# A change to a kernel

A Trainium2 kernel in raw Bass for eight cores. Each change is traced through the code before it is run; then its result is given, and at the end why.

## The inputs

From the reference program:

~~~python
D_MODEL = 1024
BATCH = 2
SEQ = 8192
DEPTH = 2
D_MIX = D_MODEL
HEAD_DIM = 64
N_HEADS = 8
N_KV_HEADS = 2
Q_PER_KV = N_HEADS // N_KV_HEADS
D_ATTN = N_HEADS * HEAD_DIM
D_KV = N_KV_HEADS * HEAD_DIM
WINDOW = 128
BLOCK = 128
N_GM_GROUPS = 8
GM_GROUP_DIM = 64
D_GM = N_GM_GROUPS * GM_GROUP_DIM
CHUNK = 128
D_IN = D_ATTN + 2 * D_KV + D_ATTN + 3 * D_GM
EPS = 1e-6
NEG_INF = -1e30
def setup_inputs(seed: int = 0) -> dict:
    key = jax.random.key(seed)
    ks = jax.random.split(key, 12)
    f32 = jnp.float32
    x = jax.random.normal(ks[0], (BATCH, SEQ, D_MODEL), f32)
    c = jax.random.normal(ks[1], (BATCH, D_MODEL), f32)
    w_ada = jax.random.normal(ks[2], (DEPTH, D_MODEL, 3 * D_MODEL), f32) * D_MODEL ** -0.5
    b_ada = jax.random.normal(ks[3], (DEPTH, 3 * D_MODEL), f32) * 0.02
    norm_gain = 1.0 + 0.01 * jax.random.normal(ks[4], (DEPTH, D_MODEL), f32)
    w_in = jax.random.normal(ks[5], (DEPTH, D_MODEL, D_IN), f32) * D_MODEL ** -0.5
    q_gain = 1.0 + 0.01 * jax.random.normal(ks[6], (DEPTH, HEAD_DIM), f32)
    k_gain = 1.0 + 0.01 * jax.random.normal(ks[7], (DEPTH, HEAD_DIM), f32)
    sink = jax.random.normal(ks[8], (DEPTH, N_HEADS), f32) * 0.5
    w_s = jax.random.normal(ks[9], (DEPTH, N_GM_GROUPS, CHUNK, CHUNK), f32) * (0.5 * CHUNK ** -0.5)
    b_s = 1.0 + 0.01 * jax.random.normal(ks[10], (DEPTH, N_GM_GROUPS, CHUNK), f32)
    w_out = jax.random.normal(ks[11], (DEPTH, D_MIX, D_MODEL), f32) * D_MIX ** -0.5
    return {"x": x, "c": c, "w_ada": w_ada, "b_ada": b_ada, "norm_gain": norm_gain,
            "w_in": w_in, "q_gain": q_gain, "k_gain": k_gain, "sink": sink,
            "w_s": w_s, "b_s": b_s, "w_out": w_out}
~~~

## The kernel

This version passes the check below. Parts that the changes do not touch are left out, as marked.

~~~python
import contextlib
import numpy as np
import ml_dtypes
import concourse.bass as bass
import concourse.mybir as mybir
from concourse.bass_utils import run_bass_kernel_spmd
F32 = mybir.dt.float32
BF16 = mybir.dt.bfloat16
AF = mybir.ActivationFunctionType
ALU = mybir.AluOpType
AX = mybir.AxisListType
D = 1024
SEQ = 8192
NCORES = 8
DEPTH = 2
D_IN = 2816
OWN = 16
NB = OWN + 4
NPAIR = 17
NCOL = 88
EPS = 1e-6
FAR = 262144.0
SECS = {"ga": (0, 512), "gg": (512, 512), "u": (1024, 512), "kv": (1536, 256), "vg": (1792, 512), "q": (2304, 512)}
class Queue:
    def __init__(self, h):
        self.h = h
        self.passed = {}
    def wait_ge(self, sem, value):
        if self.passed.get(sem, 0) < value:
            self.h.wait_ge(sem, value)
            self.passed[sem] = value
class Unit:
    def __init__(self, u, blocks, before):
        self.u, self.blocks, self.before = u, blocks, before
        self.n = len(blocks)
        self.w = self.n * 128
        self.upto = before + self.n
        self.mixed = blocks[0][0] != blocks[-1][0]
        self.layer = blocks[0][0]
        self.pair = None
        self.xslot = None
class Pair:
    def __init__(self, g, unit):
        self.g, self.unit = g, unit
        self.l = unit.layer
        self.b = [blk[1] for blk in unit.blocks]
def plan():
# ... lines 48 to 52 left out
    for n in units:
        if n.n == 2 and not n.mixed:
            n.pair = Pair(len(pairs), n)
            pairs.append(n.pair)
    slot = 0
    for n in units:
        if n.u not in (0, 10):
            n.xslot = slot % 4
            slot += 1
    return units, pairs
def _bc_last(ap, n):
    return bass.AP(tensor=ap.tensor, offset=ap.offset, ap=[list(x) for x in ap.ap] + [[0, n]])
def build_program():
    nc = bass.Bass("TRN2", target_bir_lowering=False)
    es = contextlib.ExitStack()
    def dram(name, shape, dt, kind):
        return nc.dram_tensor(name, list(shape), dt, kind=kind).ap()
    IN = "ExternalInput"
# ... lines 71 to 84 left out
    def sb(name, shape, dt):
        return es.enter_context(nc.sbuf_tensor("sb_" + name, list(shape), dt))
    def sem(name):
        return es.enter_context(nc.semaphore(name))
# ... lines 89 to 92 left out
    WA = sb("WA", [128, 8 * 2816], BF16)
    WB = sb("WB", [128, 8 * 768], BF16)
# ... lines 95 to 123 left out
    PT = [sb(f"PT{i}", [128, 512], BF16) for i in range(6)]
# ... lines 125 to 135 left out
    ps = [es.enter_context(nc.psum_tensor(f"ps{i}", [128, 512], F32)) for i in range(8)]
# ... lines 137 to 172 left out
    s_xsq, s_ml, s_ms, s_xr, s_tr, s_ht = (sem("s_" + n) for n in ("xsq", "ml", "ms", "xr", "tr", "ht"))
# ... lines 174 to 183 left out
    d_tr = sem("d_tr")
# ... lines 185 to 191 left out
    def norm_at(g):
        return {6: [9, 10], 7: [11], 8: [12, 13]}.get(g, [g + 3] if g < 6 else [g + 5] if g < 16 else [])
    def turn_at(g):
        us = {8: [11, 12]}.get(g, [g + 3] if g < 8 else [g + 4] if g < 16 else [])
        return [units[u] for u in us]
    def kv_at(g):
        us = {0: [], 8: [10, 11]}.get(g, [g + 2] if g < 8 else [g + 3])
        return [units[u] for u in us if u < len(units)]
    def at_step(g):
        p = [pairs[i] if 0 <= i < NPAIR else None for i in (g - 1, g, g + 1)]
        return p[0], p[1], p[2] if g else None
    def pe_turns(n):
        return sum(2 for m in units[:n.u + 1] if m.u not in by_dma)
    def turned(n):
        if n.u in by_dma:
            return d_tr, sum(16 * m.n for m in units[:n.u + 1] if m.u in by_dma)
        return s_tr, pe_turns(n)
    def kslot(n, i):
        return (n.u % 4) * 2 + i
    def kplace(n, i):
        return slice((n.u % 3) * 256 + i * 128, (n.u % 3) * 256 + (i + 1) * 128)
    def keys(p, i, r):
        return place[p.l, p.b[i] + r - 1]
    def done_with(n):
        return sum(p.unit.u <= n.u - 3 for p in pairs)
    def scored(n):
        return max([12 * p.g + (i * 2 + kv) * 3 + r + 1 for p in pairs for i in range(2) for kv in range(2)
                    for r in range(3) if keys(p, i, r)[0].u == n.u - 3], default=0)
    def nth_x(n):
        return sum(m.xslot == n.xslot and m.u not in early for m in units[:n.u + 1])
    def x_buf(n, i):
        if n.xslot is None:
            nth = {(0, 0): 1, (10, 0): 2, (10, 1): 3}[n.u, i]
            return xh, d_xh, 16 * nth
        if n.u in early:
            return xres[n.xslot][i], d_xe[n.u - 2][i], 16
        return xres[n.xslot][i], d_x[n.xslot][i], 16 * nth_x(n)
    def stored(n, i):
        return d_st[n.xslot][i], 16 * sum(m.xslot == n.xslot and m.pair is not None for m in units[:n.u + 1])
    def after(n):
        return next((m for m in units[n.u + 1:] if m.xslot == n.xslot), None)
    bA, bB, bC, bD = 0, 7, 1, 2
    def ada1_part(g, k):
        return (g - 2) * 2 + k if 2 <= g <= 4 else None
    def tensor_program():
        pe = Queue(nc.tensor)
        drained = [None] * 8
        def bank(i):
            if drained[i]:
                pe.wait_ge(*drained[i])
            return ps[i]
        def ada0():
# ... lines 244 to 247 left out
            for kc in range(8):
                pe.wait_ge(d_ada0[kc], 16)
                for dc in range(16):
                    m = nc.tensor.matmul(pada[:, dc:dc + 1], lhsT=ada0_st[kc][:, dc * 128:(dc + 1) * 128],
                                         rhs=cond_bf[:, kc:kc + 1], start=False, stop=(kc == 7 and dc == 15),
                                         skip_group_check=True)
            m.then_inc(s_ada0, 1)
            drained[0] = (s_adad, 1)
        def gate0(hf, bk):
            pe.wait_ge(s_condbc, 1)
            pg = bank(bk)
            for kc in range(8):
                pe.wait_ge(d_gate0[kc // 6], 16)
                m = nc.tensor.matmul(pg[:], lhsT=condbc[:, kc, :], rhs=gate0_st[kc][:, hf * 512:(hf + 1) * 512],
                                     start=(kc == 0), stop=(kc == 7))
            m.then_inc(s_g0, 1)
            drained[bk] = (s_adad, 2 + hf)
# ... lines 265 to 285 left out
        def turn(n, hf, bk):
            tb = bank(bk).bitcast(BF16)
            for c in range(4):
                for i in range(n.n):
                    pe.wait_ge(s_xr, n.before + i + 1)
                    m = nc.tensor.transpose(tb[:, c * 256 + i * 128:c * 256 + (i + 1) * 128],
                                            xr[i][:, (4 * hf + c) * 128:(4 * hf + c + 1) * 128], identb)
            m.then_inc(s_tr, 1)
            drained[bk] = (s_ht, 2 * n.u + hf + 1)
        def k_proj(n, bk):
            H = hT[n.u % 3]
            pk = bank(bk)
            parts = [(i, i + 1) for i in range(2)] if n.mixed else [(0, n.n)]
            for i0, i1 in parts:
                W = woff[n.blocks[i0][0], "kv"]
# ... lines 301 to 307 left out
        def k_norm(n, bk):
            pe.wait_ge(s_ksq, n.u + 1)
            nc.tensor.matmul(ps[bk][:, 256:256 + n.w], lhsT=BD, rhs=ksq[:, 0:n.w], start=True, stop=True
                             ).then_inc(s_kss, 1)
        def v_proj(n, bk):
            H = hT[n.u % 3]
            pv = bank(bk)
            for i in range(n.n):
                W = woff[n.blocks[i][0], "kv"]
                for kc in range(8):
                    m = nc.tensor.matmul(pv[:, i * 128:(i + 1) * 128], lhsT=H[:, kc, i * 128:(i + 1) * 128],
                                         rhs=W[:, kc, 128:256], start=(kc == 0), stop=(kc == 7))
            m.then_inc(s_vv, 1)
            drained[bk] = (s_va, n.u + 1)
        def project(p, sec, jp, bk, signal, freed):
            H = hT[p.unit.u % 3]
            W = woff[p.l, sec]
# ... lines 325 to 334 left out
        def vgm(p, i, bk):
            H = hT[p.unit.u % 3]
            W = woff[p.l, "vg"]
            pe.wait_ge(d_w["vg"], 16 * (p.l + 1))
            o = bank(bk)
            for kc in range(8):
                m = nc.tensor.matmul(o[:], lhsT=H[:, kc, i * 128:(i + 1) * 128], rhs=W[:, kc, :],
                                     start=(kc == 0), stop=(kc == 7))
            m.then_inc(s_vg, 1)
            drained[bk] = (s_vn, 2 * p.g + i + 1)
        def gmlp(p, i, bk):
            o = bank(bk)
            pe.wait_ge(d_wst[p.l], 16)
            pe.wait_ge(s_rb, DEPTH)
            nc.tensor.matmul(o[:], lhsT=Lb, rhs=Rb[:, p.l], start=True, stop=False, skip_group_check=True)
            pe.wait_ge(s_vn, 2 * p.g + i + 1)
            for gr in range(8):
                h = slice(64 * (gr % 2), 64 * (gr % 2) + 64)
                m = nc.tensor.matmul(o[h, (gr // 2) * 128:(gr // 2 + 1) * 128], lhsT=vn[i][:, gr * 64:(gr + 1) * 64],
                                     rhs=WsT[:, p.l, gr, :], start=False, stop=(gr == 7), skip_group_check=True)
            m.then_inc(s_gm, 1)
            drained[bk] = (s_ygm, 2 * p.g + i + 1)
        def q_norm(p, jp, bk):
            qss = bank(bk)
            pe.wait_ge(s_qsq, 2 * p.g + jp + 1)
            nc.tensor.matmul(qss[:], lhsT=BD, rhs=qsq[jp][:], start=True, stop=True).then_inc(s_qss, 1)
            drained[bk] = (s_tql, 2 * p.g + jp + 1)
# ... lines 362 to 392 left out
        def out(p, i, hf, bk):
            if p is None:
                return
            o = bank(bk)
            for c in range(8):
                pe.wait_ge(d_wo[hf], 16 * (p.l + 1))
                if c < 4:
                    pe.wait_ge(s_ya, 2 * p.g + i + 1)
                    y = yTa[i][:, c, :]
                else:
                    pe.wait_ge(s_ygm, 2 * p.g + i + 1)
                    y = yTm[:, c - 4, i * 128:(i + 1) * 128]
                m = nc.tensor.matmul(o[:], lhsT=y, rhs=Wout[:, hf, c, :],
                                     start=(c == 0), stop=(c == 7))
            m.then_inc(s_out, 1)
            drained[bk] = (s_oa, 4 * p.g + 2 * i + hf + 1)
        def step(g):
            prev, a, b = at_step(g)
            turns, kvs = turn_at(g), kv_at(g)
            score(a, 0, 0, 0)
            score(a, 0, 0, 1)
            project(a, "ga", 0, bA, s_ga, s_sg)
            project(a, "ga", 1, bB, s_ga, s_sg)
            project(a, "gg", 0, bC, s_gg, s_sgg)
            score(a, 0, 0, 2)
            project(a, "gg", 1, bD, s_gg, s_sgg)
            project(a, "u", 0, bA, s_u, s_ug)
            score(a, 0, 1, 0)
            out(prev, 1, 0, bB)
            k_proj(kvs[0], bC)
            ada1(g, 0, bA)
            weigh(a, 0, 0)
            vgm(a, 0, bD)
            score(a, 0, 1, 1)
            k_norm(kvs[0], bC)
            score(a, 0, 1, 2)
            out(prev, 1, 1, bA)
            if b:
                project(b, "q", 0, bB, s_q, s_qn)
            score(a, 1, 0, 0)
            weigh(a, 0, 1)
            v_proj(kvs[0], bC)
            project(a, "u", 1, bD, s_u, s_ug)
            gmlp(a, 0, bA)
            if b:
                q_norm(b, 0, bC)
            score(a, 1, 0, 1)
            score(a, 1, 0, 2)
            vgm(a, 1, bD)
            if b:
                project(b, "q", 1, bA, s_q, s_qn)
            ada1(g, 1, bC)
            score(a, 1, 1, 0)
            if turns and turns[-1].u not in by_dma:
                turn(turns[-1], 0, bC)
            score(a, 1, 1, 1)
            out(a, 0, 0, bB)
            score(a, 1, 1, 2)
            if b:
                q_norm(b, 1, bC)
            weigh(a, 1, 0)
            out(a, 0, 1, bD)
            if turns and turns[-1].u not in by_dma:
                turn(turns[-1], 1, bC)
            weigh(a, 1, 1)
            gmlp(a, 1, bB)
# ... lines 459 to 540 left out
            score(a, 0, 0, 2)
            vgm(a, 0, bC)
            score(a, 0, 1, 0)
            out(prev, 1, 0, bA)
            score(a, 0, 1, 1)
            weigh(a, 0, 0)
            k_proj(kvs[0], bB)
            score(a, 0, 1, 2)
            project(a, "u", 0, bD, s_u, s_ug)
            k_norm(kvs[0], bB)
            weigh(a, 0, 1)
            score(a, 1, 0, 0)
            score(a, 1, 0, 1)
            v_proj(kvs[0], bA)
            project(a, "u", 1, bD, s_u, s_ug)
            score(a, 1, 0, 2)
            gmlp(a, 0, bB)
            vgm(a, 1, bA)
            score(a, 1, 1, 0)
            out(prev, 1, 1, bC)
            score(a, 1, 1, 1)
            score(a, 1, 1, 2)
            weigh(a, 1, 0)
            weigh(a, 1, 1)
            out(a, 0, 0, bD)
            out(a, 0, 1, bB)
            gmlp(a, 1, bC)
            out(a, 1, 0, bA)
            out(a, 1, 1, bD)
        def eighth(g):
            prev, a, b = at_step(g)
            turns, kvs = turn_at(g), kv_at(g)
            score(a, 0, 0, 0)
            score(a, 0, 0, 1)
            project(a, "gg", 0, bA, s_gg, s_sgg)
            score(a, 0, 0, 2)
            project(a, "ga", 0, bB, s_ga, s_sg)
            project(a, "u", 0, bC, s_u, s_ug)
            project(a, "ga", 1, bD, s_ga, s_sg)
            project(a, "gg", 1, bA, s_gg, s_sgg)
            out(prev, 1, 0, bB)
            turn(turns[0], 0, bC)
            k_proj(kvs[0], bA)
            score(a, 0, 1, 0)
            weigh(a, 0, 0)
            score(a, 0, 1, 1)
            k_norm(kvs[0], bA)
            turn(turns[0], 1, bD)
            score(a, 0, 1, 2)
            out(prev, 1, 1, bB)
            score(a, 1, 0, 0)
            vgm(a, 0, bC)
            k_proj(kvs[1], bD)
            project(b, "q", 0, bA, s_q, s_qn)
            project(a, "u", 1, bB, s_u, s_ug)
            k_norm(kvs[1], bD)
            v_proj(kvs[0], bC)
            q_norm(b, 0, bB)
            weigh(a, 0, 1)
            score(a, 1, 0, 1)
            v_proj(kvs[1], bD)
            gmlp(a, 0, bB)
            vgm(a, 1, bC)
            score(a, 1, 0, 2)
            project(b, "q", 1, bA, s_q, s_qn)
            score(a, 1, 1, 0)
            turn(turns[-1], 0, bD)
            score(a, 1, 1, 1)
            weigh(a, 1, 0)
            out(a, 0, 0, bB)
            score(a, 1, 1, 2)
            q_norm(b, 1, bD)
            out(a, 0, 1, bC)
            turn(turns[-1], 1, bD)
            gmlp(a, 1, bB)
            weigh(a, 1, 1)
        pe.wait_ge(d_mats, 16)
        turn(units[0], 0, 1)
        turn(units[0], 1, 2)
        turn(units[1], 0, 7)
        turn(units[1], 1, 3)
        ada0()
        k_proj(units[0], 0)
        v_proj(units[0], 1)
        k_proj(units[1], 2)
        v_proj(units[1], 7)
        k_norm(units[0], 0)
        turn(units[2], 0, 5)
        turn(units[2], 1, 6)
        k_norm(units[1], 2)
        project(pairs[0], "q", 0, 3, s_q, s_qn)
        project(pairs[0], "q", 1, 4, s_q, s_qn)
        q_norm(pairs[0], 0, 1)
        k_proj(units[2], 0)
        q_norm(pairs[0], 1, 7)
        v_proj(units[2], 2)
        project(pairs[1], "q", 0, 5, s_q, s_qn)
        k_norm(units[2], 0)
        project(pairs[1], "q", 1, 6, s_q, s_qn)
        q_norm(pairs[1], 0, 1)
        q_norm(pairs[1], 1, 7)
        first(pairs[0], units[3])
        second(1)
        for g in range(2, 8):
            step(g)
        eighth(8)
        for g in range(9, NPAIR - 1):
            step(g)
        last(NPAIR - 1)
    def scalar_program():
        ac = Queue(nc.scalar)
        def square(gi):
            k = gi % 2
            if gi >= 2:
                ac.wait_ge(s_ml, gi - 1)
            for j, (n, i) in enumerate(groups[gi]):
                x, s, v = x_buf(n, i)
                ac.wait_ge(s, v)
                for m in units[max(n.u - 2, 0):n.u]:
                    ac.wait_ge(*turned(m))
                nc.scalar.activation(out=xr[i][:], in_=x[:], func=AF.Square, accum_out=ssb[k][:, j:j + 1]
                                     ).then_inc(s_xsq, 1)
        def scale(gi):
            k = gi % 2
            w = len(groups[gi])
            n, i = groups[gi][-1]
            ac.wait_ge(s_xsq, n.before + i + 1)
            ac.wait_ge(s_eps, 1)
            if gi >= 2:
                pn, pi = groups[gi - 2][-1]
                ac.wait_ge(s_xr, pn.before + pi + 1)
            nc.scalar.activation(out=msb[k][:, 0:w], in_=ssb[k][:, 0:w], func=AF.Ln, bias=eps_col[:, 0:1],
                                 scale=1.0 / D).then_inc(s_ml, 1)
            ac.wait_ge(s_ml, gi + 1)
            nc.scalar.activation(out=msb[k][:, 0:w], in_=msb[k][:, 0:w], func=AF.Exp, scale=-0.5).then_inc(s_ms, 1)
        def gate_attn(p, jp, bk):
            ac.wait_ge(s_ga, 2 * p.g + jp + 1)
            if p.g >= 2:
                ac.wait_ge(s_t, 2 * (p.g - 2) + 2)
            nc.scalar.activation(out=sg[p.g % 2][:, 2 * jp:2 * jp + 2, :],
                                 in_=ps[bk].rearrange("p (a b) -> p a b", a=2), func=AF.Silu).then_inc(s_sg, 1)
        def gate_gmlp(p, jp, bk):
            ac.wait_ge(s_gg, 2 * p.g + jp + 1)
            ac.wait_ge(s_ug, 2 * p.g)
            nc.scalar.activation(out=sgg[:, 2 * jp:2 * jp + 2, :], in_=ps[bk].rearrange("p (a b) -> p a b", a=2),
                                 func=AF.Silu).then_inc(s_sgg, 1)
        def k_square(n, bk):
            ac.wait_ge(s_pk, n.u + 1)
            ac.wait_ge(s_kss, n.u)
            nc.scalar.activation(out=ksq[:, 0:n.w], in_=ps[bk][:, 0:n.w], func=AF.Square).then_inc(s_ksq, 1)
        def k_scale(n, bk):
            ac.wait_ge(s_kss, n.u + 1)
            ac.wait_ge(s_kn, n.u)
            nc.scalar.activation(out=tk[:, 0:n.w], in_=ps[bk][:, 256:256 + n.w], func=AF.Ln, bias=eps_col[:, 0:1],
                                 scale=1.0 / 64).then_inc(s_tkl, 1)
            ac.wait_ge(s_tkl, n.u + 1)
            nc.scalar.activation(out=tk[:, 0:n.w], in_=tk[:, 0:n.w], func=AF.Exp, scale=-0.5).then_inc(s_tk, 1)
        def v_square(p, i, bk):
            n = 2 * p.g + i + 1
            ac.wait_ge(s_vg, n)
            ac.wait_ge(s_vred, n - 1)
            nc.scalar.activation(out=vsq[:], in_=ps[bk][:], func=AF.Square).then_inc(s_vsq, 1)
        def v_scale(p, i):
            n = 2 * p.g + i + 1
            ac.wait_ge(s_vred, n)
            nc.scalar.activation(out=ssv[i][:], in_=ssv[i][:], func=AF.Ln, bias=eps_col[:, 0:1],
                                 scale=1.0 / 64).then_inc(s_svl, 1)
            ac.wait_ge(s_svl, n)
            nc.scalar.activation(out=ssv[i][:], in_=ssv[i][:], func=AF.Exp, scale=-0.5).then_inc(s_sv, 1)
        def q_square(p, jp, bk):
            ac.wait_ge(s_q, 2 * p.g + jp + 1)
            ac.wait_ge(s_qss, 2 * p.g + jp - 1)
            nc.scalar.activation(out=qsq[jp][:], in_=ps[bk][:], func=AF.Square).then_inc(s_qsq, 1)
        def q_scale(p, jp, bk):
            n = 2 * p.g + jp + 1
            ac.wait_ge(s_qss, n)
            ac.wait_ge(s_far, 1)
            ac.wait_ge(s_qn, n - 2)
            nc.scalar.activation(out=tq[jp][:], in_=ps[bk][:], func=AF.Ln, bias=eps_col[:, 0:1],
                                 scale=1.0 / 64).then_inc(s_tql, 1)
            ac.wait_ge(s_tql, n)
            nc.scalar.activation(out=tq[jp][:], in_=tq[jp][:], func=AF.Exp, scale=-0.5).then_inc(s_tq, 1)
        def prob(p, i, kv, r):
            if p is None:
                return
            t = (i * 2 + kv) * 3 + r
            ac.wait_ge(s_sc, 12 * p.g + t + 1)
            ac.wait_ge(s_pv, 4 * p.g + 2 * i + kv - 1)
            nc.scalar.activation(out=PT[kv * 3 + r][:], in_=ps[3 + t % 2][:], func=AF.Exp).then_inc(s_pt, 1)
        def invert(p, i):
            if p is None:
                return
            n = 2 * p.g + i + 1
            ac.wait_ge(s_dd, 2 * n)
            nc.scalar.activation(out=rden[:], in_=rden[:], func=AF.Ln).then_inc(s_rl, 1)
            ac.wait_ge(s_rl, n)
            nc.scalar.activation(out=rden[:], in_=rden[:], func=AF.Exp, scale=-1.0).then_inc(s_rd, 1)
        def step(g):
            prev, a, b = at_step(g)
            kvs, norms = kv_at(g), norm_at(g)
            if norms and g not in (2, 7):
                square(norms[0])
            prob(a, 0, 0, 0)
            prob(a, 0, 0, 1)
            invert(prev, 1)
            if norms and g not in (2, 7):
                scale(norms[0])
            gate_attn(a, 0, bA)
            gate_attn(a, 1, bB)
            gate_gmlp(a, 0, bC)
            gate_gmlp(a, 1, bD)
            prob(a, 0, 0, 2)
            k_square(kvs[0], bC)
            prob(a, 0, 1, 0)
            v_square(a, 0, bD)
            k_scale(kvs[0], bC)
            v_scale(a, 0)
            prob(a, 0, 1, 1)
            prob(a, 0, 1, 2)
            if g in (2, 7):
                square(norms[0])
                scale(norms[0])
            if b:
                q_square(b, 0, bB)
            invert(a, 0)
            prob(a, 1, 0, 0)
            if b:
                q_scale(b, 0, bC)
            prob(a, 1, 0, 1)
            prob(a, 1, 0, 2)
            v_square(a, 1, bD)
            if b:
                q_square(b, 1, bA)
            prob(a, 1, 1, 0)
            v_scale(a, 1)
            prob(a, 1, 1, 1)
            if b:
                q_scale(b, 1, bC)
            prob(a, 1, 1, 2)
            if g == 6:
                square(10)
                scale(10)
        def first(a):
            prob(a, 0, 0, 0)
            prob(a, 0, 0, 1)
            prob(a, 0, 0, 2)
            prob(a, 0, 1, 0)
            prob(a, 0, 1, 1)
            gate_attn(a, 0, bD)
            gate_attn(a, 1, bA)
            gate_gmlp(a, 0, bC)
            gate_gmlp(a, 1, bB)
            prob(a, 0, 1, 2)
            prob(a, 1, 0, 0)
            prob(a, 1, 0, 1)
            v_square(a, 0, bD)
            prob(a, 1, 0, 2)
            v_square(a, 1, bA)
            v_scale(a, 0)
            v_scale(a, 1)
            invert(a, 0)
            prob(a, 1, 1, 0)
            square(3)
            scale(3)
            prob(a, 1, 1, 1)
            prob(a, 1, 1, 2)
        def second(g):
            prev, a, b = at_step(g)
            kvs, norms = kv_at(g), norm_at(g)
            prob(a, 0, 0, 0)
            prob(a, 0, 0, 1)
            gate_attn(a, 0, bD)
            prob(a, 0, 0, 2)
            invert(prev, 1)
            gate_attn(a, 1, bA)
            gate_gmlp(a, 0, bD)
            gate_gmlp(a, 1, bB)
            prob(a, 0, 1, 0)
            v_square(a, 0, bA)
            k_square(kvs[0], bC)
            v_scale(a, 0)
            prob(a, 0, 1, 1)
            prob(a, 0, 1, 2)
            square(norms[0])
            scale(norms[0])
            k_scale(kvs[0], bC)
            q_square(b, 0, bA)
            q_scale(b, 0, bC)
            prob(a, 1, 0, 0)
            prob(a, 1, 0, 1)
            prob(a, 1, 0, 2)
            invert(a, 0)
            prob(a, 1, 1, 0)
            v_square(a, 1, bD)
            prob(a, 1, 1, 1)
            q_square(b, 1, bA)
            v_scale(a, 1)
            prob(a, 1, 1, 2)
            q_scale(b, 1, bC)
        def last(g):
            prev, a, b = at_step(g)
            kvs = kv_at(g)
            prob(a, 0, 0, 0)
            prob(a, 0, 0, 1)
            invert(prev, 1)
            gate_gmlp(a, 0, bC)
            gate_attn(a, 0, bA)
            gate_attn(a, 1, bB)
            gate_gmlp(a, 1, bD)
            prob(a, 0, 0, 2)
            prob(a, 0, 1, 0)
            v_square(a, 0, bC)
            k_square(kvs[0], bB)
            prob(a, 0, 1, 1)
            prob(a, 0, 1, 2)
            k_scale(kvs[0], bB)
            prob(a, 1, 0, 0)
            v_scale(a, 0)
            prob(a, 1, 0, 1)
            invert(a, 0)
            prob(a, 1, 0, 2)
            v_square(a, 1, bA)
            prob(a, 1, 1, 0)
            prob(a, 1, 1, 1)
            prob(a, 1, 1, 2)
            v_scale(a, 1)
            invert(a, 1)
        def eighth(g):
            prev, a, b = at_step(g)
            kvs, norms = kv_at(g), norm_at(g)
            square(norms[0])
            prob(a, 0, 0, 0)
            scale(norms[0])
            prob(a, 0, 0, 1)
            invert(prev, 1)
            gate_gmlp(a, 0, bA)
            gate_attn(a, 0, bB)
            gate_gmlp(a, 1, bA)
            gate_attn(a, 1, bD)
            prob(a, 0, 0, 2)
            k_square(kvs[0], bA)
            prob(a, 0, 1, 0)
            prob(a, 0, 1, 1)
            k_scale(kvs[0], bA)
            square(13)
            v_square(a, 0, bC)
            prob(a, 0, 1, 2)
            scale(13)
            k_square(kvs[1], bD)
            v_scale(a, 0)
            q_square(b, 0, bA)
            k_scale(kvs[1], bD)
            q_scale(b, 0, bB)
            prob(a, 1, 0, 0)
            invert(a, 0)
            prob(a, 1, 0, 1)
            v_square(a, 1, bC)
            prob(a, 1, 0, 2)
            prob(a, 1, 1, 0)
            q_square(b, 1, bA)
            v_scale(a, 1)
            q_scale(b, 1, bD)
            prob(a, 1, 1, 1)
            prob(a, 1, 1, 2)
        ac.wait_ge(d_cols, 16)
        nc.scalar.activation(out=cond_bf[:], in_=ccol, func=AF.Silu).then_inc(s_cond, 1)
        nc.scalar.activation(out=es_sl[:], in_=sink_col, func=AF.Exp).then_inc(s_es, 1)
        for gi in (0, 1):
            square(gi)
            scale(gi)
        k_square(units[0], 0)
        square(2)
        scale(2)
        k_scale(units[0], 0)
        k_square(units[1], 2)
        k_scale(units[1], 2)
        q_square(pairs[0], 0, 3)
        q_square(pairs[0], 1, 4)
        q_scale(pairs[0], 0, 1)
        k_square(units[2], 0)
        q_scale(pairs[0], 1, 7)
        q_square(pairs[1], 0, 5)
        k_scale(units[2], 0)
        q_square(pairs[1], 1, 6)
        q_scale(pairs[1], 0, 1)
        q_scale(pairs[1], 1, 7)
        first(pairs[0])
        second(1)
        for g in range(2, 8):
            step(g)
        eighth(8)
        for g in range(9, NPAIR - 1):
            step(g)
        last(NPAIR - 1)
    def vector_program():
        ve = Queue(nc.vector)
        def normed(gi):
            for j, (n, i) in enumerate(groups[gi]):
                ve.wait_ge(s_ms, gi + 1)
                for m in units[max(n.u - 2, 0):n.u]:
                    ve.wait_ge(*turned(m))
                nc.vector.tensor_scalar(out=xr[i][:], in0=x_buf(n, i)[0][:], scalar1=msb[gi % 2][:, j:j + 1],
                                        scalar2=None, op0=ALU.mult).then_inc(s_xr, 1)
        def modulate(n, hf, bk):
            tb = ps[bk].bitcast(BF16)
            ve.wait_ge(s_gc, n.blocks[-1][0] + 1)
            if n.u >= 3:
                m = units[n.u - 3]
                ve.wait_ge(s_vv, m.u + 1)
                if m.pair:
                    ve.wait_ge(s_vg, 2 * m.pair.g + 2)
                    ve.wait_ge(s_u, 2 * m.pair.g + 2)
            if n.u in by_dma:
                ve.wait_ge(*turned(n))
            else:
                ve.wait_ge(s_tr, pe_turns(n) - 1 + hf)
            parts = [(i, i + 1) for i in range(2)] if n.mixed else [(0, n.n)]
            for c in range(4):
                for i0, i1 in parts:
                    l = n.blocks[i0][0]
                    kc = 4 * hf + c
                    to = hT[n.u % 3][:, kc, i0 * 128:i1 * 128]
                    x = nc.vector.tensor_scalar(
                        out=to, in0=to if n.u in by_dma else tb[:, c * 256 + i0 * 128:c * 256 + i1 * 128],
                        scalar1=Gc[:, l, kc:kc + 1], scalar2=adacol[:, l, kc:kc + 1], op0=ALU.mult, op1=ALU.add)
            x.then_inc(s_ht, 1)
        def k_place(n, bk):
            ve.wait_ge(s_pk, n.u + 1)
            ve.wait_ge(s_tk, n.u + 1)
            ve.wait_ge(s_kg8, 1)
            ve.wait_ge(s_kp, 2 * n.u)
            parts = [(i, i + 1) for i in range(2)] if n.mixed else [(0, n.n)]
            for i0, i1 in parts:
                l = n.blocks[i0][0]
                c = slice(i0 * 128, i1 * 128)
                x = nc.vector.scalar_tensor_tensor(out=Kn[:, c], in0=ps[bk][:, c], scalar=kg8[:, l:l + 1], in1=tk[:, c],
                                                   op0=ALU.mult, op1=ALU.mult)
            x.then_inc(s_kn, 1)
        def v_place(n, bk):
            ve.wait_ge(s_vv, n.u + 1)
            ve.wait_ge(s_pv, 4 * done_with(n))
            for i, (l, b) in enumerate(n.blocks):
                v0 = Vaug[:, kslot(n, i), 0, 0:64]
                to = bass.AP(tensor=v0.tensor, offset=v0.offset, ap=[list(v0.ap[0]), [192, 2], [1, 64]])
                x = nc.vector.tensor_scalar(out=to, in0=ps[bk][:, i * 128:(i + 1) * 128].rearrange(
                    "p (a e) -> p a e", a=2), scalar1=vmask[:, b:b + 1], scalar2=None, op0=ALU.mult)
            x.then_inc(s_va, 1)
        def gated_u(p, jp, bk):
            ve.wait_ge(s_u, 2 * p.g + jp + 1)
            ve.wait_ge(s_sgg, 2 * p.g + jp + 1)
            ve.wait_ge(s_ygm, 2 * p.g)
            nc.vector.tensor_tensor(out=ug[:, 2 * jp:2 * jp + 2, :], in0=ps[bk].rearrange("p (a b) -> p a b", a=2),
                                    in1=sgg[:, 2 * jp:2 * jp + 2, :], op=ALU.mult).then_inc(s_ug, 1)
        def v_reduce(p, i):
            n = 2 * p.g + i + 1
            ve.wait_ge(s_vsq, n)
            ve.wait_ge(s_vn, n - 2)
            nc.vector.tensor_reduce(out=ssv[i][:], in_=vsq[:].rearrange("p (g e) -> p g e", e=64), axis=AX.X,
                                    op=ALU.add).then_inc(s_vred, 1)
        def v_norm(p, i, bk):
            n = 2 * p.g + i + 1
            ve.wait_ge(s_sv, n)
            ve.wait_ge(s_gm, n - 2)
            nc.vector.tensor_tensor(out=vn[i].rearrange("p (g e) -> p g e", e=64),
                                    in0=ps[bk].rearrange("p (g e) -> p g e", e=64), in1=_bc_last(ssv[i][:], 64),
                                    op=ALU.mult).then_inc(s_vn, 1)
        def mixed(p, i, bk):
            ve.wait_ge(s_gm, 2 * p.g + i + 1)
            ve.wait_ge(s_ug, 2 * p.g + 2)
            ve.wait_ge(s_out, 4 * (p.g - 1) + 2 * i + 2)
            nc.vector.tensor_tensor(out=yTm[:, :, i * 128:(i + 1) * 128],
                                    in0=ps[bk].rearrange("p (a b) -> p a b", a=4),
                                    in1=ug[:, :, i * 128:(i + 1) * 128], op=ALU.mult).then_inc(s_ygm, 1)
        def q_place(p, jp, bk):
            n = 2 * p.g + jp + 1
            ve.wait_ge(s_q, n)
            ve.wait_ge(s_tq, n)
            ve.wait_ge(s_sc, 12 * (p.g - 1))
            for kv in range(2):
                half = slice(kv * 64, (kv + 1) * 64)
                x = nc.vector.scalar_tensor_tensor(
                    out=Qz[p.g % 2][kv][half, 2 * jp:2 * jp + 2, :].rearrange("p a b -> p (a b)"), in0=ps[bk][half],
                    scalar=qg_col[half, p.l:p.l + 1], in1=tq[jp][half], op0=ALU.mult, op1=ALU.mult)
            x.then_inc(s_qn, 1)
        def denominator(p, i, kv):
            if p is None:
                return
            d = slice(64 * (1 - kv), 64 * (1 - kv) + 64)
            o = slice(64 * kv, 64 * kv + 64)
            ve.wait_ge(s_pv, 4 * p.g + 2 * i + kv + 1)
            ve.wait_ge(s_ya, 2 * p.g + i)
            ve.wait_ge(s_es, 1)
            nc.vector.tensor_tensor(out=rden[o, :].rearrange("p (a b) -> p a b", a=4),
                                    in0=ps[5 + kv][d, :].rearrange("p (a b) -> p a b", a=4),
                                    in1=_bc_last(es_sl[d, p.l, :], 128), op=ALU.add).then_inc(s_dd, 1)
        def attend(p, i):
            if p is None:
                return
            n = 2 * p.g + i + 1
            ve.wait_ge(s_t, n)
            ve.wait_ge(s_out, 4 * (p.g - 1) + 2 * i + 2)
            for kv in range(2):
                h = slice(64 * kv, 64 * kv + 64)
                x = nc.vector.tensor_tensor(out=yTa[i][h], in0=ps[5 + kv][h, :].rearrange("p (a b) -> p a b", a=4),
                                            in1=rden[h, :].rearrange("p (a b) -> p a b", a=4), op=ALU.mult)
            x.then_inc(s_ya, 1)
        def out(p, i, hf, bk):
            if p is None:
                return
            n = 4 * p.g + 2 * i + hf + 1
            cols = slice(hf * 512, (hf + 1) * 512)
            xs = xres[p.unit.xslot][i][:, cols]
            ve.wait_ge(s_out, n)
            ve.wait_ge(s_adad, 3 if p.l == 0 else 9)
            nc.vector.tensor_tensor(out=ps[bk][:], in0=ps[bk][:], in1=gate_bc[:, p.l, cols], op=ALU.mult
                                    ).then_inc(s_om, 1)
            ve.wait_ge(s_om, n)
            nc.vector.tensor_tensor(out=xs, in0=ps[bk][:], in1=xs, op=ALU.add).then_inc(s_oa, 1)
        def ada1(g, k, bk):
            part = ada1_part(g, k)
            if part is None:
                return
            ve.wait_ge(s_ada1, 2 * part + 2)
            if part < 4:
                nc.vector.tensor_tensor(out=adacol[:, 1, 4 * part:4 * part + 4], in0=ps[bk][:, 0:4],
                                        in1=bada_col[:, 1, 4 * part:4 * part + 4], op=ALU.add).then_inc(s_adad, 1)
                if part == 3:
                    ve.wait_ge(s_adad, 7)
                    nc.vector.scalar_tensor_tensor(out=Gc[:, 1], in0=adacol[:, 1, 8:16], scalar=1.0, in1=ng_col[:, 1],
                                                   op0=ALU.add, op1=ALU.mult).then_inc(s_gc, 1)
            else:
                cols = slice((part - 4) * 512, (part - 3) * 512)
                ve.wait_ge(d_gbias[1], 16)
                nc.vector.tensor_tensor(out=gate_bc[:, 1, cols], in0=ps[bk][:], in1=gate_bc[:, 1, cols],
                                        op=ALU.add).then_inc(s_adad, 1)
        def gate0(hf, bk):
            ve.wait_ge(d_gbias[0], 16)
            ve.wait_ge(s_g0, hf + 1)
            cs = slice(hf * 512, (hf + 1) * 512)
            nc.vector.tensor_tensor(out=gate_bc[:, 0, cs], in0=ps[bk][:], in1=gate_bc[:, 0, cs], op=ALU.add
                                    ).then_inc(s_adad, 1)
        def far():
            ve.wait_ge(d_tab, 16)
            for kv in range(2):
                h = slice((1 - kv) * 64, (1 - kv) * 64 + 64)
                v = ec[h, 0:768].rearrange("p (v k) -> p v k", v=6)
                nc.vector.tensor_copy(
                    out=Kz[kv][h].rearrange("p v (s k) -> p v s k", s=6),
                    in_=bass.AP(tensor=v.tensor, offset=v.offset, ap=[list(v.ap[0]), list(v.ap[1]), [0, 6], list(v.ap[2])]))
                v = ec[h, 768:1024].rearrange("p (a q) -> p a q", a=4)
                for i in range(2):
                    x = nc.vector.tensor_copy(
                        out=Qz[i][kv][h].rearrange("p a (s q) -> p a s q", s=4),
                        in_=bass.AP(tensor=v.tensor, offset=v.offset,
                                    ap=[list(v.ap[0]), list(v.ap[1]), [0, 4], list(v.ap[2])]))
            x.then_inc(s_far, 1)
        def tables():
            ve.wait_ge(d_bs, 16)
            for l, st in enumerate((stg, stg2)):
                nc.vector.tensor_copy(out=Rb[:, l], in_=st).then_inc(s_rbh, 1)
                ve.wait_ge(s_rbh, l + 1)
                nc.vector.tensor_tensor(out=st[64:128], in0=st[64:128], in1=Rb[64:128, l], op=ALU.subtract
                                        ).then_inc(s_rbl, 1)
                ve.wait_ge(s_rbl, l + 1)
                nc.vector.tensor_copy(out=Rb[64:128, l], in_=st[64:128]).then_inc(s_rb, 1)
        def step(g):
            prev, a, b = at_step(g)
            turns, kvs, norms = turn_at(g), kv_at(g), norm_at(g)
            attend(prev, 1)
            if norms and g not in (2, 7):
                normed(norms[0])
            gated_u(a, 0, bA)
            out(prev, 1, 0, bB)
            ada1(g, 0, bA)
            v_reduce(a, 0)
            denominator(a, 0, 0)
            k_place(kvs[0], bC)
            v_norm(a, 0, bD)
            out(prev, 1, 1, bA)
            denominator(a, 0, 1)
            v_place(kvs[0], bC)
            if g in (2, 7):
                normed(norms[0])
            gated_u(a, 1, bD)
            mixed(a, 0, bA)
            attend(a, 0)
            if b:
                q_place(b, 0, bB)
            v_reduce(a, 1)
            ada1(g, 1, bC)
            if turns:
                modulate(turns[-1], 0, bC)
            v_norm(a, 1, bD)
            out(a, 0, 0, bB)
            if b:
                q_place(b, 1, bA)
            denominator(a, 1, 0)
            denominator(a, 1, 1)
            mixed(a, 1, bB)
            if turns:
                modulate(turns[-1], 1, bC)
            out(a, 0, 1, bD)
            if g == 6:
                normed(10)
        def first(a, n):
            v_reduce(a, 0)
            denominator(a, 0, 0)
            denominator(a, 0, 1)
            v_reduce(a, 1)
            v_norm(a, 0, bD)
            v_norm(a, 1, bA)
            attend(a, 0)
            gated_u(a, 0, bC)
            normed(3)
            gated_u(a, 1, bB)
            mixed(a, 0, bD)
            mixed(a, 1, bA)
            modulate(n, 0, bC)
            denominator(a, 1, 0)
            denominator(a, 1, 1)
            modulate(n, 1, bB)
        def second(g):
            prev, a, b = at_step(g)
            turns, kvs, norms = turn_at(g), kv_at(g), norm_at(g)
            gate0(0, bA)
            gated_u(a, 0, bC)
            attend(prev, 1)
            v_reduce(a, 0)
            gated_u(a, 1, bD)
            gate0(1, bB)
            denominator(a, 0, 0)
            v_norm(a, 0, bA)
            normed(norms[0])
            denominator(a, 0, 1)
            v_place(kvs[0], bB)
            k_place(kvs[0], bC)
            out(prev, 0, 0, bD)
            out(prev, 0, 1, bB)
            out(prev, 1, 0, bD)
            out(prev, 1, 1, bC)
            q_place(b, 0, bA)
            mixed(a, 0, bB)
            attend(a, 0)
            v_reduce(a, 1)
            modulate(turns[-1], 0, bC)
            v_norm(a, 1, bD)
            out(a, 0, 0, bB)
            q_place(b, 1, bA)
            denominator(a, 1, 0)
            denominator(a, 1, 1)
            mixed(a, 1, bB)
            modulate(turns[-1], 1, bC)
            out(a, 0, 1, bD)
        def last(g):
            prev, a, b = at_step(g)
            kvs = kv_at(g)
            attend(prev, 1)
            v_reduce(a, 0)
            out(prev, 1, 0, bA)
            denominator(a, 0, 0)
            gated_u(a, 0, bD)
            denominator(a, 0, 1)
            k_place(kvs[0], bB)
            v_place(kvs[0], bA)
            v_norm(a, 0, bC)
            gated_u(a, 1, bD)
            mixed(a, 0, bB)
            attend(a, 0)
            v_reduce(a, 1)
            out(prev, 1, 1, bC)
            denominator(a, 1, 0)
            denominator(a, 1, 1)
            v_norm(a, 1, bA)
            out(a, 0, 0, bD)
            attend(a, 1)
            mixed(a, 1, bC)
            out(a, 0, 1, bB)
            out(a, 1, 0, bA)
            out(a, 1, 1, bD)
        def eighth(g):
            prev, a, b = at_step(g)
            turns, kvs, norms = turn_at(g), kv_at(g), norm_at(g)
            normed(norms[0])
            gated_u(a, 0, bC)
            attend(prev, 1)
            out(prev, 1, 0, bB)
            modulate(turns[0], 0, bC)
            denominator(a, 0, 0)
            modulate(turns[0], 1, bD)
            k_place(kvs[0], bA)
            out(prev, 1, 1, bB)
            v_reduce(a, 0)
            normed(13)
            v_norm(a, 0, bC)
            gated_u(a, 1, bB)
            k_place(kvs[1], bD)
            v_place(kvs[0], bC)
            denominator(a, 0, 1)
            q_place(b, 0, bA)
            v_place(kvs[1], bD)
            mixed(a, 0, bB)
            attend(a, 0)
            v_reduce(a, 1)
            modulate(turns[-1], 0, bD)
            v_norm(a, 1, bC)
            out(a, 0, 0, bB)
            denominator(a, 1, 0)
            q_place(b, 1, bA)
            denominator(a, 1, 1)
            mixed(a, 1, bB)
            out(a, 0, 1, bC)
            modulate(turns[-1], 1, bD)
        nc.vector.memset(eps_col[:], EPS).then_inc(s_eps, 1)
        nc.vector.memset(zer[:], 0.0).then_inc(s_zer, 1)
        nc.vector.memset(gate_bc[:, :, 0:512], 0.0).then_inc(s_stg, 1)
        ve.wait_ge(d_cols, 16)
        nc.vector.tensor_scalar(out=kg8[:], in0=kg_col, scalar1=0.125, scalar2=None, op0=ALU.mult).then_inc(s_kg8, 1)
        normed(0)
        ve.wait_ge(s_cond, 1)
        ve.wait_ge(s_xr, units[0].upto)
        nc.vector.tensor_copy(out=condbc, in_=_bc_last(cond_bf[:], 128)).then_inc(s_condbc, 1)
        normed(1)
        far()
        tables()
        ve.wait_ge(s_ada0, 1)
        nc.vector.tensor_tensor(out=adacol[:, 0], in0=ps[0][:, 0:16], in1=bada_col[:, 0], op=ALU.add
                                ).then_inc(s_adad, 1)
        ve.wait_ge(s_adad, 1)
        nc.vector.scalar_tensor_tensor(out=Gc[:, 0], in0=adacol[:, 0, 8:16], scalar=1.0, in1=ng_col[:, 0],
                                       op0=ALU.add, op1=ALU.mult).then_inc(s_gc, 1)
        modulate(units[0], 0, 1)
        modulate(units[0], 1, 2)
        modulate(units[1], 0, 7)
        modulate(units[1], 1, 3)
        v_place(units[0], 1)
        normed(2)
        v_place(units[1], 7)
        k_place(units[0], 0)
        modulate(units[2], 0, 5)
        modulate(units[2], 1, 6)
        k_place(units[1], 2)
        q_place(pairs[0], 0, 3)
        q_place(pairs[0], 1, 4)
        v_place(units[2], 2)
        k_place(units[2], 0)
        q_place(pairs[1], 0, 5)
        q_place(pairs[1], 1, 6)
        first(pairs[0], units[3])
        second(1)
        for g in range(2, 8):
            step(g)
        eighth(8)
        for g in range(9, NPAIR - 1):
            step(g)
        last(NPAIR - 1)
    def gpsimd_program():
        po = Queue(nc.gpsimd)
        copies = [0]
        def load_sec(l, k):
            nc.gpsimd.dma_start(out=woff[l, k], in_=w_in[k][l]).then_inc(d_w[k], 16)
        def load_wout(l):
            for h in range(2):
                if l:
                    po.wait_ge(s_out, 35 + h)
                nc.gpsimd.dma_start(out=Wout[:, h], in_=w_out[l, h]).then_inc(d_wo[h], 16)
        def load_x(n):
            for i in range(2):
                x, landed, v = x_buf(n, i)
                b = n.blocks[i][1]
                nc.gpsimd.dma_start(out=x[:], in_=xin[b * 128:(b + 1) * 128, :]).then_inc(landed, 16)
        def load_ada1(pc):
            if pc >= 4:
                po.wait_ge(s_ada1, pc - 3)
            nc.gpsimd.dma_start(out=ada1_st[pc % 4], in_=ada1_d[:, pc]).then_inc(d_ada1[pc % 4], 16)
        def ones(n):
            po.wait_ge(s_pv, 4 * done_with(n))
            po.wait_ge(s_kp, copies[0])
            for i, (l, b) in enumerate(n.blocks):
                m = vmask[:, b:b + 1]
                x = nc.gpsimd.tensor_copy(
                    out=Vaug[:, kslot(n, i)].rearrange("p a e -> p (a e)")[:, 64:192],
                    in_=bass.AP(tensor=m.tensor, offset=m.offset, ap=[list(m.ap[0]), [0, 128]]))
            x.then_inc(s_vo, 1)
# ... lines 1324 to 1336 left out
        def weight(p, i):
            if p is None:
                return
            po.wait_ge(s_rd, 2 * p.g + i + 1)
            po.wait_ge(s_kp, copies[0])
            po.wait_ge(s_sg, 2 * p.g + 2)
            r = rden[:].rearrange("p (a b) -> p a b", a=4)
            nc.gpsimd.tensor_tensor(out=r, in0=r, in1=sg[p.g % 2][:, :, i * 128:(i + 1) * 128], op=ALU.mult
                                    ).then_inc(s_t, 1)
        def step(g):
            prev, a, b = at_step(g)
            kvs = kv_at(g)
            for n in kvs:
                ones(n)
            weight(prev, 1)
            if g == 8:
                po.wait_ge(s_ga, 18)
                load_sec(1, "ga")
                po.wait_ge(s_gg, 18)
                load_sec(1, "gg")
            if g == 9:
                load_wout(1)
            for n in kvs[:-1]:
                copy_k(n, 0)
                copy_k(n, 1)
            if g == 8:
                po.wait_ge(s_u, 18)
                load_sec(1, "u")
            if len(kvs) == 1:
                copy_k(kvs[0], 0)
                copy_k(kvs[0], 1)
            weight(a, 0)
            if len(kvs) == 2:
                copy_k(kvs[1], 0)
                copy_k(kvs[1], 1)
            if g == 1:
                po.wait_ge(s_g0, 2)
            if 1 <= g <= 3:
                for pc in range(4 * g - 4, 4 * g):
                    load_ada1(pc)
            if g == 4:
                po.wait_ge(s_ada1, 12)
                load_sec(1, "kv")
                load_sec(1, "q")
            if g == 8:
                po.wait_ge(s_vg, 18)
                load_sec(1, "vg")
# ... lines 1384 to 1408 left out
    def sync_program():
        sy = Queue(nc.sync)
        def load_x(n, i):
            l, b = n.blocks[i]
            x, s, v = x_buf(n, i)
            frm = xin
            if l == 1:
                frm = x1_d
                sy.wait_ge(*stored(*place[0, b]))
            nc.sync.dma_start(out=x[:], in_=frm[b * 128:(b + 1) * 128, :]).then_inc(s, 16)
        def store(p, i):
            if p is None:
                return
            b = p.b[i]
            to = x1_d[b * 128:(b + 1) * 128, :] if p.l == 0 else out_d[(b - 2) * 128:(b - 1) * 128, :]
            sy.wait_ge(s_oa, 4 * p.g + 2 * i + 2)
            nc.sync.dma_start(out=to, in_=xres[p.unit.xslot][i][:]).then_inc(d_st[p.unit.xslot][i], 16)
        def turn(n):
            m = units[n.u - 3]
            sy.wait_ge(s_vv, m.u + 1)
            if m.pair:
                sy.wait_ge(s_vg, 2 * m.pair.g + 2)
                sy.wait_ge(s_u, 2 * m.pair.g + 2)
            for i in range(n.n):
                sy.wait_ge(s_xr, n.before + i + 1)
                nc.sync.dma_start_transpose(out=hT[n.u % 3][:, :, i * 128:(i + 1) * 128], in_=xr[i][:]
                                            ).then_inc(d_tr, 16)
        def refill(p):
            n = after(p.unit) if p else None
            if n is None:
                return
            for i in range(n.n):
                sy.wait_ge(*stored(p.unit, i))
                load_x(n, i)
# ... lines 1443 to 1472 left out
        for s in range(4):
            for i in range(2):
                last = max((m for m in units if m.xslot == s and m.pair), key=lambda m: m.u)
                sy.wait_ge(*stored(last, i))
    tensor_program()
# ... lines 1478 to 1482 left out
def _host_constants():
# ... lines 1484 to 1486 left out
    E = np.zeros((128, 1024), np.float64)
# ... lines 1488 to 1497 left out
    E = E.astype(np.float32).astype(ml_dtypes.bfloat16)
# ... lines 1499 to 1506 left out
    return E, bd.astype(ml_dtypes.bfloat16), lb.astype(ml_dtypes.bfloat16), np.eye(128, dtype=np.float32)
_HEADS = [h for j in range(4) for h in (j, 4 + j)]
def _rows(w):
    s = w.shape
    return np.ascontiguousarray(np.moveaxis(w.reshape(s[:-2] + (8, 128, s[-1])), -3, -2))
def make_in_maps(x, c, w_ada, b_ada, norm_gain, w_in, q_gain, k_gain, sink, w_s, b_s, w_out):
# ... lines 1513 to 1535 left out
    for core in range(NCORES):
# ... lines 1537 to 1548 left out
        per += [np.tile(g.T, (2, 1)) for g in (q_gain, k_gain)]
# ... lines 1550 to 1555 left out
_CACHE = {}
def kernel(x, c, w_ada, b_ada, norm_gain, w_in, q_gain, k_gain, sink, w_s, b_s, w_out):
    in_maps = make_in_maps(x, c, w_ada, b_ada, norm_gain, w_in, q_gain, k_gain, sink, w_s, b_s, w_out)
    if "nc" not in _CACHE:
        _CACHE["nc"] = build_program()
    nc, _es = _CACHE["nc"]
    res = run_bass_kernel_spmd(nc, in_maps, core_ids=list(range(NCORES)))
    out = np.zeros((2, SEQ, D), np.float32)
    for core in range(NCORES):
        b = core // 4
        ci = core % 4
        out[b, ci * 2048:(ci + 1) * 2048] = res.results[core]["out"]
    return out
~~~

## The check

Each version is built for the chip and then run in the instruction-level simulator with its race detector on. The run must end, and the outputs must be finite and agree with the reference within bounds. A version can fail by a data race, a semaphore race, a deadlock, NaN or inf, wrong values, a read of memory that it has not written, or a refusal by the build. The simulator fills memory that was never written with NaN and refuses most reads of bytes that still belong to an earlier tile.

## Change 1, to the kernel above

~~~diff
--- before.py
+++ after.py
@@ -757,7 +757,7 @@
             v_scale(a, 0)
             prob(a, 0, 1, 1)
             prob(a, 0, 1, 2)
-            if g in (2, 7):
+            if g in (2, 3, 7):
                 square(norms[0])
                 scale(norms[0])
             if b:
@@ -1119,7 +1119,7 @@
             out(prev, 1, 1, bA)
             denominator(a, 0, 1)
             v_place(kvs[0], bC)
-            if g in (2, 7):
+            if g in (2, 3, 7):
                 normed(norms[0])
             gated_u(a, 1, bD)
             mixed(a, 0, bA)
~~~

### Trace

1. Hunk one, `scalar_program.step`: `if g in (2, 3, 7):` now also issues `square(norms[0])` and `scale(norms[0])` after `prob(a, 0, 1, 2)` for g = 3. It touches xr, ssb, msb, s_xsq, s_ml, s_ms. Hunk two, `vector_program.step`: `normed(norms[0])` after `v_place(kvs[0], bC)` for g = 3. It touches msb, the x buffer, xr, s_xr. No bank, shape or pool changes.

2. Is the early call of g = 3 taken away? The early guard in the scalar step is `if norms and g not in (2, 7):` before both `square(norms[0])` and `scale(norms[0])`, and the diff leaves it alone. The vector step has the same guard, `if norms and g not in (2, 7): normed(norms[0])`, also unchanged. `norm_at(3)` gives `[g + 3]` = [6]. So for g = 3 both guards hold: group 6 is squared, scaled and normed twice. For g = 2 and 7 only the late copy runs; for g = 4 only the early one. The change is therefore a duplication, not a move.

3. Counts on the first copy, g = 3, gi = 6, k = 0. `square(6)` waits s_ml >= 5. `scale(6)` issues Ln (s_ml becomes 7), waits s_ml >= 7, then issues Exp (s_ms becomes 7). `normed(6)` waits s_ms >= 7. These are the passing counts: seven groups, 0 to 6, each adding one.

4. Counts on the second copy. `Queue.wait_ge` emits a wait only if `self.passed.get(sem, 0) < value`. In the scalar queue s_xsq at `n.before + i + 1` and s_ml at 7 are already recorded, so neither wait is emitted. The second Ln reads ssb[0] with no wait for the second Square's accumulator, and the second Exp reads msb[0] with no wait for the second Ln. The Trainium skill's ScalarE and VectorE material (the VectorE page on DRAIN) says a same-engine read after write is not made safe by the queue: a ScalarE accumulator result used by the next op was measured stale.

5. Does anything order the second `normed(6)` after the second `scale(6)`? On the vector queue s_ms at 7 is already passed, and so are the `turned(m)` waits, so no wait is emitted. The instruction just before is `v_place(kvs[0], bC)`, waiting s_vv from `v_proj`. On TensorE that stands before the second group's consumers. The scalar work before the second Square, `prob(a, 0, 1, 2)`, may be behind `v_proj` through `weigh(a, 0, 1)`, whose body is left out; but that reaches only the exponentials issued before the second Square, not the Square, Ln or Exp. So VectorE can read `msb[0]` while ScalarE is writing it with Ln and Exp.

6. Does the first `normed(6)` collide with the second Square? `v_scale(a, 0)` on ScalarE waits s_vred from `v_reduce(a, 0)`, issued on VectorE after the first normed and ahead of the second Square. VectorE's queue is strict FIFO, so that pair is plausibly ordered; this place gives no firm finding.

7. The second Square's main output is `out=xr[i][:]`, and the second normed also writes `out=xr[i][:]`. In passing code s_ms separates these through scale. Here that wait is elided as in step 5, so two engines write the same xr bytes with no order. If Square lands last, xr holds squares.

8. Readers of xr: `turn_at(3)` gives unit 6. Both transposing paths wait s_xr at `n.before + i + 1`, which the first normed already meets. If unit 6 is in by_dma (its definition is left out), the sync queue's transpose may read xr while the second Square writes it, since Square waits only for `units[max(n.u - 2, 0):n.u]`, without n itself. If it is turned by TensorE, the turn comes later in the step, behind `ada1(g, 1, bC)` for g = 3. The finding in steps 5 and 7 needs neither.

9. Later trips: s_ml and s_ms now run one ahead, and s_xsq and s_xr run ahead by the group's size. In g = 4, `normed(7)` waits s_ms >= 8, which the duplicate Exp already meets, so `msb[1]` can be read before `scale(7)` has written it. The same slack reaches groups to the end. Can it hang? All waits are `>=` and counts only grow too high, so no wait becomes unreachable on these lines.

10. Weighing: the unordered pair on msb[0] and xr at g = 3 stands on every schedule because the waits are absent from the program, and it comes before any wrong value reaches an output. The over-advanced counts are secondary and come later. The forecast is a data race on msb or xr, reported while step 3 runs.

Verdict before the run: it fails with a data race (chance of passing: 2 in 100).

### Result

The version failed with a data race.

~~~text
RaceCondition: Single-core race (core 0)
WRITE(sb_xr0) without proper synchronization with prior op READ(sb_xr0) that updates d_tr to 80, but this WRITE only waited on d_tr >= 64. The prior op is SDMA packets on HWDGE queue of SP (qSPDynamicHW) engines 0,1,2,3,4,5,6,7,8,9,10,11,12,13,14,15 (#22 on engine 0).
Prior Instruction I-9151 :  SP DmaTransposeAnt out=[dt.bfloat16@sb_hT0_set:[[2048, 128], [256, 8], [1, 128]]] in=[dt.bfloat16@sb_xr0_set:[[1024, 128], [1, 1024]]] tile_src_rows=16 tile_src_cols=128  update:S[d_tr]+=16
Current Instruction I-6036 : ACT Activation out=[dt.bfloat16@sb_xr0_set:[[1024, 128], [1, 1024]], dt.float32@sb_ssb0_set:[[2, 128], [1, 1]]] in=[dt.float32@sb_xres1_0_set:[[1024, 128], [1, 1024]], 0, 1, 0] func=ActivationFunctionType.Square  update:S[s_xsq]++1
  Fi
~~~

## Trying a fix

Steps 2 and 8 found it: the early guards still admit g = 3, so group 6 runs twice. The message's Square reads unit 6's xres1_0; it waited d_tr >= 64, while unit 6's own transpose reads xr0 and raises d_tr to 80. The three early guards must exclude 3.

~~~diff
--- before.py
+++ after.py
@@ -739,10 +739,10 @@
             prev, a, b = at_step(g)
             kvs, norms = kv_at(g), norm_at(g)
-            if norms and g not in (2, 7):
+            if norms and g not in (2, 3, 7):
                 square(norms[0])
             prob(a, 0, 0, 0)
             prob(a, 0, 0, 1)
             invert(prev, 1)
-            if norms and g not in (2, 7):
+            if norms and g not in (2, 3, 7):
                 scale(norms[0])
             gate_attn(a, 0, bA)
@@ -1108,5 +1108,5 @@
             turns, kvs, norms = turn_at(g), kv_at(g), norm_at(g)
             attend(prev, 1)
-            if norms and g not in (2, 7):
+            if norms and g not in (2, 3, 7):
                 normed(norms[0])
             gated_u(a, 0, bA)
~~~

Group 6 is squared, scaled and normed once, so xr[0] is written only before unit 6's transpose, and s_xsq, s_ml, s_ms and s_xr regain their passing counts. The new risk is a deadlock from the later s_xr, since the sync order is left out. The printed scalar and vector work ahead of the late calls needs nothing from group 6, and g = 2 already runs in this order, so a pass is likely. Chance of passing: 90 in 100.

The patched version passed the check.

The pass confirms that with one run of group 6 no race or deadlock shows in the simulator; the patched version was not run on a chip. The patch cures the fault and keeps the late place, giving up the earlier start at g = 3. The forecast's "written only before unit 6's transpose" is false: group 7 writes `xr[i]` later, after waiting on `turned(m)` for unit 6. The definition of `by_dma` is left out; that unit 6 is turned by DMA is read from the message, whose transpose of xr0 raises d_tr past the 64 that the Square's waits for units 4 and 5 cover.

## Why change 1 failed

The rule comes from the message and the code: a write must be ordered after the read, for instance by a wait that covers the reader's own increment or by a chain of waits that leads back to one. `units[max(n.u - 2, 0):n.u]` leaves out n itself, and the message finds no other order. In the kernel before the change the one Square came before unit 6's `normed`, and the transpose waits s_xr, so it could not have begun. A chip is exposed too: the overview page of the Trainium skill calls unsynced concurrent access a real hazard (not run).

The trace in hindsight. The forecast was right. Step 2 decided it, and step 8 named the reported pair; its doubt over `by_dma` is settled as far as the message's DMA transpose fits block 0 of unit 6. Step 10 put the scalar and vector pair on msb and xr first; the run stopped at another pair, so those are unconfirmed by a run, though the code lacks their waits. Step 9's slack recounts right: s_ms reaches 8 before `scale(7)`. The patched version has neither fault, as each call runs once.

To carry over. When a guarded call gains a later place for one iteration, check that the guard at the earlier place loses it; a second run of a stage whose waits name only earlier units is not held back by readers of its own first result.
